# A change to a kernel

A Trainium2 kernel in Tile. Each change is traced through the code before it is run; then its result is given, and at the end why.

## The inputs

From the reference program:

~~~python
D_MODEL = 1024
BATCH = 1
SEQ = 512
DEPTH = 2
N_MIXERS = 2
EXPAND = 2
D_INNER = EXPAND * D_MODEL
M_HEADS = 4
M_HEAD_DIM = D_INNER // M_HEADS
CONV_WIDTH = 4
G_HEADS = 4
G_KEY_DIM = D_INNER // 2
G_KEY_HEAD = G_KEY_DIM // G_HEADS
G_VAL_HEAD = D_INNER // G_HEADS
G_GATE_RANK = 16
G_GATE_TAU = 16.0
G_IN_WIDTH = 2 * G_KEY_DIM + 2 * D_INNER + G_GATE_RANK
CHUNK = 64
NORM_EPS = 1e-6
N_MLSTM_LAYERS = (DEPTH + 1) // 2
N_GLA_LAYERS = DEPTH // 2
kernel_name = 'hybrid_mlstm_gla_sandwich'
_drawn_inputs = setup_inputs
def setup_inputs(seed: int = 0) -> dict:
    key = jax.random.key(seed)
    ks = jax.random.split(key, 24)
    nA, nB, E, D = N_MLSTM_LAYERS, N_GLA_LAYERS, D_INNER, D_MODEL
    def nrm(k, shape, scale=1.0):
        return jax.random.normal(k, shape, jnp.float32) * scale
    f_bias = jnp.linspace(3.0, 6.0, M_HEADS, dtype=jnp.float32)[None, :] + nrm(ks[10], (nA, M_HEADS), 0.1)
    i_bias = nrm(ks[11], (nA, M_HEADS), 0.1)
    return {
        'x': nrm(ks[0], (BATCH, SEQ, D)),
        'pre_norm_w': 1.0 + nrm(ks[1], (DEPTH, D), 0.02),
        'post_norm_w': 1.0 + nrm(ks[2], (DEPTH, D), 0.02),
        'm_w_in': nrm(ks[3], (nA, D, 2 * E), D ** -0.5),
        'm_conv_w': nrm(ks[4], (nA, CONV_WIDTH, E), CONV_WIDTH ** -0.5),
        'm_conv_b': nrm(ks[5], (nA, E), 0.02),
        'm_wq': nrm(ks[6], (nA, M_HEADS, M_HEAD_DIM, M_HEAD_DIM), M_HEAD_DIM ** -0.5),
        'm_wk': nrm(ks[7], (nA, M_HEADS, M_HEAD_DIM, M_HEAD_DIM), M_HEAD_DIM ** -0.5),
        'm_wv': nrm(ks[8], (nA, M_HEADS, M_HEAD_DIM, M_HEAD_DIM), M_HEAD_DIM ** -0.5),
        'm_w_gate': nrm(ks[9], (nA, 3 * E, 2 * M_HEADS), 0.1 * (3 * E) ** -0.5),
        'm_b_gate': jnp.concatenate([i_bias, f_bias], axis=-1),
        'm_norm_w': 1.0 + nrm(ks[12], (nA, E), 0.02),
        'm_skip': 1.0 + nrm(ks[13], (nA, E), 0.02),
        'm_w_out': nrm(ks[14], (nA, E, D), E ** -0.5),
        'g_w_in': nrm(ks[15], (nB, D, G_IN_WIDTH), D ** -0.5),
        'g_w_gate_up': nrm(ks[16], (nB, G_GATE_RANK, G_KEY_DIM), G_GATE_RANK ** -0.5),
        'g_b_gate': nrm(ks[17], (nB, G_KEY_DIM), 0.1),
        'g_norm_w': 1.0 + nrm(ks[18], (nB, E), 0.02),
        'g_w_out': nrm(ks[19], (nB, E, D), E ** -0.5),
    }
def setup_inputs(seed=0):
    import zlib
    import numpy as np
    out = dict(_drawn_inputs(seed))
    spreads = {}
    factors = {}
    for name, (base, spread) in spreads.items():
        noise = np.random.default_rng([zlib.crc32(name.encode()), seed]).standard_normal(out[name].shape)
        drawn = base * np.exp(spread * noise) if base else spread * noise
        out[name] = __import__('jax').numpy.asarray(drawn.astype(out[name].dtype))
    for name, factor in factors.items():
        out[name] = (out[name] * factor).astype(out[name].dtype)
    return out
~~~

## The kernel

This version passes the check below.

~~~python
from contextlib import ExitStack
import numpy as np
import concourse.bass as bass
import concourse.tile as tile
from concourse import mybir
from concourse._compat import with_exitstack
F32 = mybir.dt.float32
F32R = mybir.dt.float32r
I32 = mybir.dt.int32
AF = mybir.ActivationFunctionType
ALU = mybir.AluOpType
AX = mybir.AxisListType
P = 128
T = 512
D = 1024
E = 2048
KD = D // P
KE = E // P
NH = 4
HT = 4
EPS = 1e-6
NEG = -1.0e30
OFF = [0, 512, 896, 1152]
WID = [512, 384, 256, 128]
SW = 1280
PV_PRE = 0
PV_POST = 16
PV_CW = 32
PV_CB = 96
PV_MNW = 112
PV_SKIP = 128
PV_GB = 144
PV_GNW = 152
PV_BI = 168
PV_BF = 169
NPV = 170
MAX_HALF = 32.0
NT2 = 63
LA = 2
def exact_scores(nc, A, G, qraw, kraw, sq, masks, tmps, pss, mm, lvl_masks):
    for i in range(2):
        nc.sync.dma_start(masks[i], lvl_masks[i])
    e, sc = tmps
    for h in range(NH):
        nc.vector.memset(A[h], 0.0)
        for lv, half in enumerate([256, 128, 64, 32, 16, 8, 4, 2, 1, 0]):
            for i in range(2):
                g, q, k = (z[2 * h + i] for z in (G, qraw, kraw))
                if half == 0:
                    nc.vector.tensor_copy(sq[i], q)
                    nc.vector.tensor_copy(sq[2 + i], k)
                    continue
                gb = g.rearrange("p (b t) -> p b t", t=2 * half)
                nc.vector.tensor_sub(e.rearrange("p (b t) -> p b t", t=2 * half), gb,
                                     gb[:, :, half - 1:half].broadcast_to(list(gb.shape)))
                nc.scalar.activation(e, e, AF.Abs)
                nc.scalar.activation(e, e, AF.Exp, scale=-1.0 / 16)
                nc.vector.tensor_mul(sq[i], q, e)
                nc.vector.tensor_mul(sq[2 + i], k, e)
            if half >= P:
                for sb in range(4):
                    s0 = sb * P
                    if s0 % (2 * half) >= half:
                        continue
                    t0 = s0 - s0 % (2 * half) + half
                    ps = pss[sb % 2]
                    for i in range(2):
                        mm(ps[:, 0:half], sq[2 + i][:, s0:s0 + P], sq[i][:, t0:t0 + half], i == 0, i == 1)
                    a0 = OFF[sb] + t0 - s0
                    nc.scalar.mul(A[h][:, a0:a0 + half], ps[:, 0:half], 1.0 / 16)
                continue
            m = masks[(lv - 2) // 4][:, (lv - 2) % 4 * P:((lv - 2) % 4 + 1) * P]
            for sb in range(4):
                ps = pss[sb % 2]
                sl = slice(sb * P, (sb + 1) * P)
                for i in range(2):
                    mm(ps[:, 0:P], sq[2 + i][:, sl], sq[i][:, sl], i == 0, i == 1)
                nc.scalar.mul(sc[:, sl], ps[:, 0:P], 1.0 / 16)
                nc.vector.copy_predicated(A[h][:, OFF[sb]:OFF[sb] + P], m, sc[:, sl])
@with_exitstack
def tile_mlstm_gla(ctx, tc, xT, pvec, cst, wg, wgv, w_min, w_qk, w_v, w_mout,
                   w_gqk, w_gr, w_gu, w_gv, w_gz, w_gout, lvl_masks, outT):
    nc = tc.nc
    cp = ctx.enter_context(tc.tile_pool(name="cp", bufs=1))
    wp = ctx.enter_context(tc.tile_pool(name="wp", bufs=3))
    tp = ctx.enter_context(tc.tile_pool(name="tp", bufs=1))
    dp = ctx.enter_context(tc.tile_pool(name="dp", bufs=1, space=bass.MemoryType.DRAM))
    pp = ctx.enter_context(tc.tile_pool(name="pp", bufs=1, space=bass.MemoryType.PSUM))
    ctx.enter_context(tc.manual_schedule(engines={mybir.EngineType.PE, mybir.EngineType.Activation,
                                                  mybir.EngineType.DVE}))
    def t2(name, dt=F32):
        return tp.tile([P, T], dt, tag="t2", bufs=NT2, name=name)
    def t2s(name, n, dt=F32):
        return [t2(f"{name}{i}", dt) for i in range(n)]
    def t5(name, dt=F32):
        return tp.tile([P, SW], dt, tag="t5", bufs=7, name=name)
    def psum(name):
        return pp.tile([P, T], F32, tag="ps", bufs=8, name=name)
    def mm(out, lhsT, rhs, start, stop):
        nc.tensor.matmul(out, lhsT=lhsT, rhs=rhs, start=start, stop=stop)
    HALF = [slice(0, T // 2), slice(T // 2, T)]
    FULL = slice(0, T)
    table = [None]
    def use(name):
        if table[0] != name:
            nc.scalar.preload_act_table_set(name)
            table[0] = name
    LNEXP, SILU = "natural_log_exp_and_others", "silu_and_others"
    def split(hi, lo, src):
        nc.scalar.copy(hi, src)
        nc.vector.tensor_sub(lo, src, hi.bitcast(F32))
    jobs, laters, steps, spare = [], [], [], []
    def job(fn, *srcs, n=1, b=0, la=LA):
        jobs.append((fn, srcs, n, b, la))
    def later(k, fn):
        laters.append([k, fn])
    def load_raw(src):
        raw = wp.tile([P, 1024], F32, tag="raw", name="raw")
        nc.sync.dma_start(raw, src)
        return raw
    def split_chunk(raw, kind):
        if kind == "ring":
            hi = wp.tile([P, 1024], F32R, tag="whi", name="whi")
            lo = wp.tile([P, 1024], F32R, tag="wlo", name="wlo")
        elif kind == "keep":
            hi, lo = t5("khi", F32R)[:, 0:1024], t5("klo", F32R)[:, 0:1024]
        else:
            hi, lo = t2s("khi", 2, F32R), t2s("klo", 2, F32R)
            for i in range(2):
                split(hi[i], lo[i], raw[:, i * T:(i + 1) * T])
            return hi, lo
        split(hi, lo, raw)
        return [hi[:, 0:T], hi[:, T:]], [lo[:, 0:T], lo[:, T:]]
    def part(w, off, n):
        return w[off // T][:, off % T:off % T + n]
    def run_jobs():
        srcs = [x for j in jobs for x in j[1]]
        raws, ready, used = [], [], 0
        for fn, ss, n, b, la in jobs:
            used += len(ss)
            while len(ready) < min(used + la, len(srcs)):
                while len(raws) < min(len(ready) + 3, len(srcs)):
                    raws.append(load_raw(srcs[len(raws)][0]))
                i = len(ready)
                ready.append(split_chunk(raws[i], srcs[i][1]))
            due = [x for x in laters if x[0] <= 1]
            for x in laters:
                x[0] -= 1
            for x in due:
                laters.remove(x)
                x[1]()
            for _ in range(n):
                if steps:
                    steps.pop(0)()
            for _ in range(b):
                if spare:
                    spare.pop(0)()
            fn(*ready[used - len(ss):used])
        assert not steps and not laters and not spare
        jobs.clear()
    ring = lambda ap: (ap, "ring")
    keep = lambda ap: (ap, "keep")
    use(SILU)
    xt = t2s("x", KD)
    pv = cp.tile([P, NPV], F32, name="pv")
    nc.scalar.dma_start(pv, pvec)
    def col(i, rows=P):
        return pv[0:rows, i:i + 1]
    raw0 = [wp.tile([P, 1024], F32, tag="raw", name="raw") for _ in range(2)]
    cs = cp.tile([P, 4 * P + 20], F32, name="cs")
    def load_half(i, j):
        sl = slice(j * T, (j + 1) * T)
        nc.sync.dma_start(raw0[i][:, sl], w_min[i][:, sl])
    for k in range(KD):
        nc.sync.dma_start(xt[k], xT[k * P:(k + 1) * P])
        if k < 2:
            load_half(k, 0)
        elif k == 3:
            load_half(0, 1)
            load_half(1, 1)
    nc.sync.dma_start(cs, cst)
    ident = cs[:, 0:P]
    ones_f = cs[:, P:2 * P]
    selg = cs[:, 3 * P:4 * P]
    csr = cp.tile([P, 3 * P + 20], F32R, name="csr")
    ident_r = csr[:, 0:P]
    ones_r = csr[:, P:2 * P]
    mneg_r = csr[:, 2 * P:3 * P]
    sel_r = csr[:, 3 * P:3 * P + 20]
    epst = cp.tile([P, 1], F32, name="epst")
    nc.vector.memset(epst, EPS)
    tiny = cp.tile([P, 1], F32, name="tiny")
    nc.vector.memset(tiny, 1e-37)
    warm = t2("warm", F32R)
    nc.vector.memset(warm.bitcast(F32), 0.0)
    wps = psum("warm")
    for _ in range(9):
        mm(wps, warm[:, 0:P], warm, True, True)
    def rstd_of(acc, n, sl=FULL):
        ps = psum("ssq")[:, sl]
        mm(ps, ones_f, acc[:, sl], True, True)
        rs = t2("rs")
        use(LNEXP)
        nc.scalar.activation(rs[:, sl], ps, AF.Ln, bias=epst, scale=1.0 / n)
        nc.scalar.activation(rs[:, sl], rs[:, sl], AF.Exp, scale=-0.5)
        return rs
    def add_square(acc, src, sl=FULL, eng=nc.vector):
        sq = t2("sq")
        nc.scalar.square(sq[:, sl], src)
        if acc is None:
            return sq
        eng.tensor_add(acc[:, sl], acc[:, sl], sq[:, sl])
        return acc
    def proj(ps, chunk, rhi, rlo, start=True, stop=True, sl=FULL):
        whi, wlo = chunk
        n = len(rhi)
        for k in range(n):
            wh, wl = part(whi, k * P, P), part(wlo, k * P, P)
            mm(ps, wh, rhi[k][:, sl], start and k == 0, False)
            mm(ps, wh, rlo[k][:, sl], False, False)
            mm(ps, wl, rhi[k][:, sl], False, stop and k == n - 1)
    def natural(pss, chunk, base, lhi, llo, total):
        whi, wlo = chunk
        for kk in range(2):
            k = base + kk
            wh, wl = whi[kk], wlo[kk]
            for st in range(4):
                tb = slice(st * P, (st + 1) * P)
                mm(pss[st], lhi[k][:, tb], wh, k == 0, False)
                mm(pss[st], lhi[k][:, tb], wl, False, False)
                mm(pss[st], llo[k][:, tb], wh, False, k == total - 1)
    ghi, glo = t2s("ghi", KD, F32R), t2s("glo", KD, F32R)
    first = []
    fps = [psum(f"u0{i}") for i in range(2)]
    def first_mm(i, k):
        (whi, wlo), ps = first[i], fps[i]
        wh, wl = part(whi, k * P, P), part(wlo, k * P, P)
        mm(ps, wh, ghi[k], k == 0, False)
        mm(ps, wh, glo[k], False, False)
        mm(ps, wl, ghi[k], False, k == KD - 1)
    def split_half(raw, hl, i):
        sl = slice(i * T, (i + 1) * T)
        split(hl[0][:, sl], hl[1][:, sl], raw[:, sl])
    wfirst = [[wp.tile([P, 1024], F32R, tag=t, name=t) for t in ("whi", "wlo")] for _ in range(2)]
    first = [[[w[:, 0:T], w[:, T:]] for w in hl] for hl in wfirst]
    for k in range(KD):
        nc.scalar.activation(ghi[k], xt[k], AF.Identity, scale=col(PV_PRE + k))
        nc.vector.scalar_tensor_tensor(glo[k], xt[k], col(PV_PRE + k), ghi[k].bitcast(F32),
                                       op0=ALU.mult, op1=ALU.subtract)
        if k < 2:
            split_half(raw0[k], wfirst[k], 0)
        elif k == 3:
            for i in range(2):
                split_half(raw0[i], wfirst[i], 1)
        first_mm(0, k)
        if k:
            for kk in ((0, 1) if k == 1 else (k,)):
                first_mm(1, kk)
    nc.vector.tensor_copy(csr[:, 0:3 * P], cs[:, 0:3 * P])
    nc.vector.tensor_copy(csr[:, 3 * P:], cs[:, 4 * P:])
    wgs = t2("wgs")[:, 0:256].rearrange("p (a b) -> p a b", b=8)
    wgr = t2("wgr", F32R).rearrange("p (a b) -> p a b", b=16)
    nc.scalar.dma_start(wgs, wg)
    hhi, hlo = t2s("hhi", KD, F32R), t2s("hlo", KD, F32R)
    uc_d = dp.tile([KE, P, T], F32, name="uc_d")
    gacc = psum("gacc")
    gcount = [0]
    def gate_add(w, hi, lo):
        for r in (hi, lo):
            mm(gacc[0:16, :], w, r, gcount[0] == 0, False)
            gcount[0] += 1
    vg = cp.tile([P, NH, 4, 8], F32, name="vg")
    vmean = cp.tile([P, 4 * NH], F32, name="vmean")
    def v_gate_load(h, g):
        st["wv", h, g] = t2("wv")
        nc.sync.dma_start(st["wv", h, g], wgv[h, g:g + 1, :].broadcast_to([P, T]))
    def v_gate(h, g, i):
        j, w, o = t2("vp"), st["wv", h, g], vg[:, h, i, g:g + 1]
        if (g + i) % 2 and (h < NH - 1 or g < 4):
            nc.gpsimd.tensor_mul(j, V[h][i], w)
            later(2, lambda: nc.scalar.activation(j, j, AF.Copy, accum_out=o))
        else:
            nc.vector.scalar_tensor_tensor(j, V[h][i], 1.0, w, op0=ALU.mult, op1=ALU.mult, accum_out=o)
        if i == 3 and g + 4 < 8:
            v_gate_load(h, g + 4)
    def v_gates(h):
        for g in range(4):
            v_gate_load(h, g)
        spare.extend([lambda g=g, i=i: v_gate(h, g, i) for g in range(8) for i in range(4)])
    def v_gates_end():
        for h in range(1, NH):
            nc.vector.tensor_add(vg[:, 0], vg[:, 0], vg[:, h])
        for i in range(4):
            mm(gacc[0:8, i * P:(i + 1) * P], vg[:, 0, i, :], ident, False, i == 3)
    A = [None] * NH
    V = [None] * NH
    st = {}
    uh, ul, ch, cl, q, kq = ({} for _ in range(6))
    def u_split(n, src):
        uh[n], ul[n] = t2("uhi", F32R), t2("ulo", F32R)
        split(uh[n], ul[n], src)
    def u_conv(n, src):
        c = t2("conv")
        nc.scalar.activation(c, src, AF.Identity, bias=col(PV_CB + n), scale=col(PV_CW + 48 + n))
        for j in range(1, 4):
            nc.vector.scalar_tensor_tensor(c[:, j:], src[:, 0:T - j], col(PV_CW + 16 * (3 - j) + n),
                                           c[:, j:], op0=ALU.mult, op1=ALU.add)
        def act():
            uc = t2("uc")
            use(SILU)
            nc.scalar.activation(uc, c, AF.Silu)
            ch[n], cl[n] = t2("chi", F32R), t2("clo", F32R)
            split(ch[n], cl[n], uc)
            us = t2("us")
            nc.scalar.mul(us, uc, col(PV_SKIP + n))
            nc.sync.dma_start(uc_d[n], us)
        later(1, act)
    def u_scaled(ns, pss):
        us = t2s("u32", len(ns))
        for u, ps in zip(us, pss):
            nc.vector.tensor_mul(u, ps, st["rsx"])
        for n, u in zip(ns, us):
            u_split(n, u)
        steps.extend([lambda n=n, u=u: u_conv(n, u) for n, u in zip(ns, us)])
    def h_step(ks):
        hs = t2s("hf", len(ks))
        for k, hf in zip(ks, hs):
            nc.vector.scalar_tensor_tensor(hf, xt[k], col(PV_PRE + k), st["rsx"], op0=ALU.mult, op1=ALU.mult)
        for k, hf in zip(ks, hs):
            split(hhi[k], hlo[k], hf)
    def u_job(n):
        def run(chunk):
            ps = psum("u")
            if n < 4:
                proj(ps, chunk, ghi, glo)
                fps.append(ps)
            else:
                proj(ps, chunk, hhi, hlo)
                u_split(n, ps)
                u_conv(n, ps)
            if n == 2:
                acc = None
                for k in range(KD):
                    acc = add_square(acc, xt[k])
                st["accx"] = acc
            if n == 3:
                st["rsx"] = rstd_of(st["accx"], D)
                u_scaled(range(4), fps)
                steps.extend([lambda k=k: h_step((k, k + 1)) for k in range(0, KD, 2)])
        job(run, ring(w_min[n]), b=3)
    def v_evac(h, pss):
        V[h] = t2s(f"V{h}", 4)
        for i in range(4):
            nc.scalar.activation(V[h][i], pss[i], AF.Copy, accum_out=vmean[:, 4 * h + i:4 * h + i + 1])
        c = vmean[:, 4 * h:4 * h + 4]
        nc.vector.tensor_scalar_mul(c, c, -1.0 / T)
        v_gates(h)
    def v_job(h, c):
        def run(chunk):
            if c == 0:
                st["v"] = [psum("v") for _ in range(4)]
            pss = st["v"]
            natural(pss, chunk, 2 * c, [uh[4 * h + i] for i in range(4)], [ul[4 * h + i] for i in range(4)], 4)
            if c == 1:
                later(2 if h else 1, lambda: v_evac(h, pss))
        job(run, ring(w_v[2 * h + c]), n=1, b=4)
    def qk_job(h, which, c):
        d = (q, kq)[which]
        def run(chunk):
            whi, wlo = chunk
            for e in range(2):
                n = 4 * h + 2 * c + e
                ps = psum("qk")
                for k in range(4):
                    wh, wl = part(whi, k * 256 + e * P, P), part(wlo, k * 256 + e * P, P)
                    mm(ps, wh, ch[4 * h + k], k == 0, False)
                    mm(ps, wh, cl[4 * h + k], False, False)
                    mm(ps, wl, ch[4 * h + k], False, k == 3)
                d[n] = t2("qkh", F32R), t2("qkl", F32R)
                split(*d[n], ps)
            def gates():
                for e in range(2):
                    n = 4 * h + 2 * c + e
                    gate_add(wgr[:, 16 * which + n, :], *d[n])
            later(2 if h else 3, gates)
        job(run, ring(w_qk[which, 2 * h + c]), n=1, b=(1, 4, 4, 6)[h])
    def score(h):
        A[h] = t5(f"A{h}")
        for sb in range(4):
            ps = psum("sc")
            ts = slice(sb * P, T)
            sl = slice(sb * P, (sb + 1) * P)
            o = ps[:, 0:WID[sb]]
            for i in range(4):
                n = 4 * h + i
                mm(o, kq[n][0][:, sl], q[n][0][:, ts], i == 0, False)
                mm(o, kq[n][0][:, sl], q[n][1][:, ts], False, False)
                mm(o, kq[n][1][:, sl], q[n][0][:, ts], False, i == 3)
            nc.scalar.mul(A[h][:, OFF[sb]:OFF[sb] + WID[sb]], o, float(T) ** -0.5)
    zs = [None] * KE
    znext = [0]
    raw_z = []
    def z_job(n=1, b=0, early=False):
        i = znext[0]
        znext[0] += 1
        def run(chunk):
            ps = psum("z")
            proj(ps, chunk, *((ghi, glo) if early else (hhi, hlo)))
            def evac():
                zs[i] = t2(f"z{i}")
                if early:
                    nc.vector.tensor_mul(zs[i], ps, st["rsx"])
                else:
                    nc.scalar.copy(zs[i], ps)
                raw_z.append(i)
            later(1, evac)
        job(run, ring(w_min[16 + i]), n=n, b=b)
    def silu_z():
        use(SILU)
        for i in raw_z:
            nc.scalar.activation(zs[i], zs[i], AF.Silu)
        raw_z.clear()
    nc.scalar.copy(wgr[:, :, 0:8], wgs)
    nc.vector.tensor_sub(wgr[:, :, 8:16], wgs, wgr[:, :, 0:8].bitcast(F32))
    for h in range(NH):
        for i in range(4):
            if 4 * h + i >= 2:
                u_job(4 * h + i)
        if h == 0:
            for _ in range(2):
                z_job(n=2, early=True)
        for c in range(2):
            v_job(h, c)
        if h:
            job(lambda h=h: score(h - 1), b=8)
        for which in range(2):
            for c in range(2):
                qk_job(h, which, c)
    R16 = 16
    br = tp.tile([P, T], F32R, tag="br", name="br")
    ac = cp.tile([P, 4 * R16], F32, name="ac")
    g = {}
    def rows(name):
        g[name] = t2(name)[0:R16, :]
        return g[name]
    def gates1():
        v_gates_end()
        nc.vector.memset(br.bitcast(F32), 0.0)
        nc.vector.memset(rows("zr"), 0.0)
        nc.scalar.copy(rows("gs"), gacc[0:16, :])
    def gates2():
        ips, fps = psum("ips"), psum("fps")
        mm(fps[0:R16, :], selg[0:16, 16:32], g["gs"], True, True)
        mm(ips[0:R16, :], selg[0:16, 0:16], g["gs"], True, True)
        gi, ab, lf = rows("gi"), rows("ab"), rows("lf")
        nc.scalar.activation(ab, fps[0:R16, :], AF.Abs, bias=col(PV_BF, R16))
        nc.vector.tensor_scalar(lf, fps[0:R16, :], scalar1=col(PV_BF, R16), scalar2=0.0,
                                op0=ALU.add, op1=ALU.min)
        use(LNEXP)
        nc.scalar.activation(ab, ab, AF.Exp, scale=-1.0)
        nc.scalar.activation(ab, ab, AF.Ln, bias=1.0)
        nc.scalar.activation(gi, ips[0:R16, :], AF.Identity, bias=col(PV_BI, R16))
        nc.vector.tensor_sub(lf, lf, ab)
        mrow, fm, gl, ar, bb = (rows(n) for n in ("mrow", "fm", "gl", "ar", "bb"))
        nc.vector.tensor_tensor(fm.rearrange("p (b t) -> p b t", t=P), lf.rearrange("p (b t) -> p b t", t=P),
                                selg[0:R16, 32:36].unsqueeze(2).broadcast_to([R16, 4, P]), op=ALU.mult)
        nc.vector.tensor_tensor_scan(gl, fm, g["zr"], 0.0, op0=ALU.add, op1=ALU.add)
        nc.vector.tensor_sub(ar, gi, gl)
        nc.vector.tensor_tensor_scan(mrow, lf, gi, 0.0, op0=ALU.add, op1=ALU.max)
        nc.vector.tensor_scalar_max(mrow, mrow, 0.0)
        nc.vector.tensor_sub(bb, gl, mrow)
    def gates3():
        nc.scalar.copy(br[0:16, :], g["bb"])
        nc.scalar.copy(br[64:80, :], g["mrow"])
        nc.vector.tensor_sub(br[32:48, :], g["bb"], br[0:16, :].bitcast(F32))
        nc.vector.tensor_sub(br[96:112, :], g["mrow"], br[64:80, :].bitcast(F32))
        aps = psum("aps")
        for sb in range(4):
            nc.tensor.transpose(aps[:, sb * R16:(sb + 1) * R16], g["ar"][:, sb * P:(sb + 1) * P],
                                ident[0:R16, 0:R16])
        nc.vector.tensor_copy(ac, aps[:, 0:4 * R16])
    yhi, ylo = [None] * KE, [None] * KE
    S, VS, EM = {}, {}, {}
    def split_scores(h):
        S[h] = t5("shi", F32R), t5("slo", F32R)
        split(*S[h], A[h])
    W = {}
    def decay(h):
        use(LNEXP)
        W[h] = t5("w")
        for sb in range(4):
            ps = psum("dm")
            j = 4 * h + sb
            n = WID[sb]
            mm(ps[:, 0:n], sel_r[0:112, j:j + 1].broadcast_to([112, P]), br[0:112, sb * P:T], True, False)
            mm(ps[:, 0:P], ident_r, mneg_r, False, True)
            nc.scalar.activation(W[h][:, OFF[sb]:OFF[sb] + n], ps[:, 0:n], AF.Exp,
                                 bias=ac[:, sb * R16 + j:sb * R16 + j + 1])
        mps = psum("mps")
        mm(mps, sel_r[0:112, 16 + h:17 + h].broadcast_to([112, P]), br[0:112, :], True, True)
        EM[h] = t2("em")
        nc.scalar.activation(EM[h], mps, AF.Exp, scale=-1.0)
    def weigh(h):
        nc.vector.tensor_mul(A[h], A[h], W[h])
    def split_v(h):
        VS[h] = t2s("vhi", 4, F32R), t2s("vlo", 4, F32R)
        for i in range(4):
            hi, lo = VS[h][0][i], VS[h][1][i]
            vm = vmean[:, 4 * h + i:4 * h + i + 1]
            nc.scalar.activation(hi, V[h][i], AF.Identity, bias=vm)
            nc.vector.scalar_tensor_tensor(lo, V[h][i], vm, hi.bitcast(F32), op0=ALU.add, op1=ALU.subtract)
    def attend(ps, h, vt):
        vs = slice(vt * P, (vt + 1) * P)
        (shi, slo), (vhi, vlo) = S[h], VS[h]
        for sb in range(4):
            o = ps[:, sb * P:T]
            sl = slice(OFF[sb], OFF[sb] + WID[sb])
            mm(o, vhi[sb][:, vs], shi[:, sl], sb == 0, False)
            mm(o, vhi[sb][:, vs], slo[:, sl], False, False)
            mm(o, vlo[sb][:, vs], shi[:, sl], False, sb == 3)
    HC, ACC, E2, NUM = {}, {}, {}, {}
    def m_num(h):
        den = psum("den")
        shi, slo = S[h]
        for sb in range(4):
            sl = slice(OFF[sb], OFF[sb] + WID[sb])
            mm(den[:, sb * P:T], ones_r, shi[:, sl], sb == 0, False)
            mm(den[:, sb * P:T], ones_r, slo[:, sl], False, sb == 3)
        ad = t2("ad")
        nc.scalar.activation(ad, den, AF.Abs)
        nc.vector.tensor_max(ad, ad, EM[h])
        if steps:
            steps.pop(0)()
        NUM[h] = [psum("num") for _ in range(4)]
        sqs = []
        for vt in range(4):
            attend(NUM[h][vt], h, vt)
            sqs.append(t2("sq"))
            nc.scalar.square(sqs[vt], NUM[h][vt])
            if vt:
                nc.gpsimd.tensor_add(sqs[0], sqs[0], sqs[vt])
        ACC[h] = sqs[0]
        E2[h] = t2("e2")
        nc.scalar.activation(E2[h], ad, AF.Square, scale=EPS ** 0.5)
    def m_scale(h):
        HC[h] = t2s("hc", 4)
        for vt in range(4):
            n = 4 * h + vt
            nc.vector.scalar_tensor_tensor(HC[h][vt], NUM[h][vt], col(PV_MNW + n), zs[n], op0=ALU.mult, op1=ALU.mult)
    def load_uc(n):
        st["uc", n] = t2("ucr")
        nc.sync.dma_start(st["uc", n], uc_d[n])
    def m_skip(h):
        for vt in range(4):
            n = 4 * h + vt
            if vt < 2:
                load_uc(n + 2)
            nc.gpsimd.tensor_mul(zs[n], st["uc", n], zs[n])
    def m_rstd(h):
        ps = psum("ssq")
        mm(ps, ones_f, ACC[h], True, True)
        rs = t2("rs")
        use(LNEXP)
        nc.vector.scalar_tensor_tensor(rs, ps, 1.0 / T, E2[h], op0=ALU.mult, op1=ALU.add)
        nc.scalar.activation(rs, rs, AF.Ln, bias=tiny)
        nc.scalar.activation(rs, rs, AF.Exp, scale=-0.5)
        st["rs", h] = rs
    def g_rstd(h):
        st["rs", h] = rstd_of(ACC[h], T)
    def m_y(h, vts):
        for vt in vts:
            nc.vector.tensor_mul(HC[h][vt], HC[h][vt], st["rs", h])
        for vt in vts:
            nc.vector.tensor_add(HC[h][vt], HC[h][vt], zs[4 * h + vt])
    def y_split(h, vts):
        for vt in vts:
            n = 4 * h + vt
            yhi[n], ylo[n] = t2(f"yhi{n}", F32R), t2(f"ylo{n}", F32R)
            split(yhi[n], ylo[n], HC[h][vt])
    z_job(b=8)
    job(lambda: score(NH - 1))
    job(gates1)
    job(silu_z, n=0)
    z_job()
    job(silu_z, n=0)
    job(gates2)
    z_job()
    z_job()
    job(gates3)
    z_job()
    job(lambda: (decay(0), weigh(0), split_scores(0), split_v(0)))
    job(lambda: (load_uc(0), load_uc(1)), n=0)
    z_job()
    job(lambda: (decay(1), steps.extend([lambda: None, lambda: (weigh(1), split_scores(1))])))
    def head_steps(h):
        m_rstd(h)
        if h + 2 < NH:
            decay(h + 2)
        m_y(h, (0, 1))
        if h + 1 == NH:
            m_y(h, (2, 3))
            y_split(h, range(4))
        else:
            steps.extend([lambda: (split_v(h + 1), m_y(h, (2, 3)), silu_z(), load_uc(4 * h + 4), load_uc(4 * h + 5)),
                          lambda: None,
                          lambda: y_split(h, range(4))])
            if h + 2 < NH:
                steps.append(lambda: (weigh(h + 2), split_scores(h + 2)))
    OUT = {}
    NF = 3
    def out_full(layer, n, mid=None):
        def run(chunk):
            for half in range(2):
                OUT["ps", n, half] = psum("op")[:, HALF[half]]
                proj(OUT["ps", n, half], chunk, yhi[0:8], ylo[0:8], True, False, HALF[half])
                if mid and half == 0:
                    mid()
        job(run, ring((w_mout, w_gout)[layer][2 * n]))
    def out_job(layer, n, c, half, after=None):
        sl = HALF[half]
        def run(chunk):
            r = slice(8 * c, 8 * c + 8)
            if c == 0:
                OUT["ps", n, half] = psum("op")[:, sl]
            ps = OUT["ps", n, half]
            assert c == 0 or all(yhi[r])
            proj(ps, chunk, yhi[r], ylo[r], c == 0, c == 1, sl)
            if c == 1:
                if n == 0 and half == 0:
                    OUT["o"] = t2s("o", KD)
                OUT["acc", half] = add_square(OUT["acc", half] if n else None, ps, sl)
                nc.scalar.mul(OUT["o"][n][:, sl], ps, col(PV_POST + KD * layer + n))
            if after:
                after()
        job(run, ring((w_mout, w_gout)[layer][2 * n + c]))
    def residual(layer, half, src, done):
        sl = HALF[half]
        xr = {}
        def load(k):
            if k < KD:
                xr[k] = t2("xr")[:, sl]
                nc.sync.dma_start(xr[k], src(k)[:, sl])
        def rstd():
            OUT["rs", half] = rstd_of(OUT["acc", half], D, sl)
            load(0)
            load(1)
        def add(k):
            o = OUT["o"]
            if k < KD:
                nc.vector.tensor_mul(o[k][:, sl], o[k][:, sl], OUT["rs", half][:, sl])
            if k > 1:
                done(k - 2, o[k - 2][:, sl], sl)
            if 1 <= k <= KD:
                nc.vector.tensor_add(o[k - 1][:, sl], o[k - 1][:, sl], xr[k - 1])
                load(k + 1)
        return rstd, add
    def out_stage(layer, early, after_half, done=0, ahead=0):
        for n in range(done, NF):
            out_full(layer, n, early if n == done and not layer else None)
            if n == done and layer:
                job(early, n=0)
        for n in range(NF, NF + ahead):
            out_job(layer, n, 0, 0)
        for half in range(2):
            for n in range(KD):
                if n >= NF + ahead * (half == 0):
                    out_job(layer, n, 0, half)
                out_job(layer, n, 1, half, after_half if (n, half) == (0, 1) else None)
    for h in range(NH):
        job(lambda h=h: (m_num(h), m_scale(h), m_skip(h)), n=0)
        if h < NH - 1:
            z_job()
            job(lambda h=h: head_steps(h), n=0)
            for i in range((2, 3, 0)[h]):
                z_job(n=i < 2)
            if h == 2:
                for n in range(2):
                    out_full(0, n)
    x1_d = dp.tile([KD, P, T], F32, name="x1_d")
    ghi2, glo2 = [None] * KD, [None] * KD
    x_rows = lambda k: xT[k * P:(k + 1) * P]
    acc2 = {}
    def x1_done(k, x1, sl):
        if ghi2[k] is None:
            ghi2[k], glo2[k] = t2(f"g2h{k}", F32R), t2(f"g2l{k}", F32R)
        nc.scalar.activation(ghi2[k][:, sl], x1, AF.Identity, scale=col(PV_PRE + 8 + k))
        nc.vector.scalar_tensor_tensor(glo2[k][:, sl], x1, col(PV_PRE + 8 + k),
                                       ghi2[k][:, sl].bitcast(F32), op0=ALU.mult, op1=ALU.subtract)
        acc2[sl.start] = add_square(acc2.get(sl.start), x1, sl, nc.gpsimd)
        nc.sync.dma_start(x1_d[k][:, sl], x1)
    def after_half0():
        rstd, add = residual(0, 0, x_rows, x1_done)
        steps.append(rstd)
        steps.extend([lambda k=k: add(k) for k in range(KD + 2)])
    rstdB, addB = residual(0, 1, x_rows, x1_done)
    out_stage(0, lambda: (head_steps(NH - 1), steps.extend([lambda: None] * 4 + [lambda i=i: gla_weights(i // 2, i % 2) for i in range(4)])),
              after_half0, 2, 2)
    wrst, guw = [None] * 2, [None] * 2
    def gla_weights(i, part):
        if i + part == 0:
            wgrr = st["wgrr"] = t2("wgrr")[:, 0:128].rearrange("p (a b) -> p a b", b=16)
            nc.sync.dma_start(wgrr, w_gr)
            st["wg5"] = t5("wrst", F32R), t5("guw", F32R)
        wr, gw = st["wg5"]
        if part:
            gur = st["gur"]
            guw[i] = gw[:, T * i:T * (i + 1)]
            nc.scalar.copy(guw[i][0:96], gur[0:96])
            nc.vector.tensor_sub(guw[i][64:96], gur[64:96], guw[i][64:96].bitcast(F32))
            return
        wrst[i] = wr[:, 384 * i:384 * (i + 1)].rearrange("p (k a b c) -> p k a b c", k=4, a=3, b=2)
        gur = st["gur"] = t2("gur")
        for g6 in range(6):
            nc.sync.dma_start(gur[16 * g6:16 * (g6 + 1), :], w_gu[:, i * T:(i + 1) * T])
        for g3 in range(3):
            ws, wd = st["wgrr"][:, 4 * i:4 * i + 4, :], wrst[i]
            nc.scalar.copy(wd[:, :, g3, 0, :], ws)
            nc.vector.tensor_sub(wd[:, :, g3, 1, :], ws, wd[:, :, g3, 0, :].bitcast(F32))
    rst = tp.tile([96, T], F32R, tag="br", name="rst")
    rs1 = cp.tile([P, T], F32, name="rs1")
    rcol = cp.tile([P, 4], F32, name="rcol")
    def low_rank(half):
        sl = HALF[half]
        ps = psum("rps")[0:96, sl]
        for k in range(KD):
            lw = wrst[k // 4][:, k % 4].rearrange("p a b c -> p (a b c)")
            mm(ps, lw, ghi2[k][:, sl], k == 0, False)
            mm(ps, lw, glo2[k][:, sl], False, k == KD - 1)
        st["rps", half] = ps
    def low_rank_evac(half):
        sl = HALF[half]
        r = t2("r")[0:96, sl]
        nc.vector.tensor_mul(r, st["rps", half], rs1[0:96, sl])
        nc.scalar.copy(rst[:, sl], r)
        nc.vector.tensor_sub(rst[32:64, sl], r[32:64], rst[32:64, sl].bitcast(F32))
    def pre_rstd(half):
        sl = HALF[half]
        ps = psum("ssq")[:, sl]
        mm(ps, ones_f, acc2[sl.start][:, sl], True, True)
        use(LNEXP)
        nc.scalar.activation(rs1[:, sl], ps, AF.Ln, bias=epst, scale=1.0 / D)
        nc.scalar.activation(rs1[:, sl], rs1[:, sl], AF.Exp, scale=-0.5)
    def rstd_columns():
        ps = psum("rc")
        for i in range(4):
            nc.tensor.transpose(ps[:, i * P:(i + 1) * P], rs1[:, i * P:(i + 1) * P], ident)
        nc.vector.tensor_copy(rcol, ps.rearrange("p (a b) -> p a b", b=P)[:, :, 0])
    G = [None] * 8
    nref = cp.tile([P, 8], F32, name="nref")
    psc, nsc, pbi, nbi = (cp.tile([P, 8], F32, name=f"gx{i}") for i in range(4))
    def gate_up(j):
        ps = psum("gu")
        mm(ps, guw[j // 4][0:96, j % 4 * P:(j % 4 + 1) * P], rst, True, True)
        ax, mn = t2("ax"), t2("mn")
        nc.scalar.activation(ax, ps, AF.Abs, bias=col(PV_GB + j))
        nc.vector.tensor_scalar(mn, ps, scalar1=col(PV_GB + j), scalar2=0.0, op0=ALU.add, op1=ALU.min)
        use(LNEXP)
        nc.scalar.activation(ax, ax, AF.Exp, scale=-1.0)
        nc.scalar.activation(ax, ax, AF.Ln, bias=1.0)
        G[j] = t2(f"G{j}")
        gg = G[j]
        nc.vector.tensor_tensor_scan(gg, mn, ax, 0.0, op0=ALU.add, op1=ALU.subtract)
        c = slice(j, j + 1)
        nc.vector.tensor_scalar_mul(nref[:, c], gg[:, T - 1:T], -1.0 / 32.0)
        nc.vector.tensor_scalar(psc[:, c], nref[:, c], scalar1=MAX_HALF, scalar2=1.0 / 16.0,
                                op0=ALU.is_le, op1=ALU.mult)
        nc.vector.tensor_scalar_mul(nsc[:, c], psc[:, c], -1.0)
        nc.vector.tensor_scalar(pbi[:, c], psc[:, c], scalar1=nref[:, c], scalar2=16.0,
                                op0=ALU.mult, op1=ALU.mult)
        nc.vector.tensor_scalar_mul(nbi[:, c], pbi[:, c], -1.0)
    qraw, kraw = [None] * 8, [None] * 8
    sqk = [None] * 2
    def gqk(which, j, chunk, sl=FULL):
        raw = (qraw, kraw)[which]
        if raw[j] is None:
            raw[j] = t2("qkraw")
        ps = psum("gqk")[:, sl]
        proj(ps, chunk, ghi2, glo2, True, True, sl)
        return lambda: nc.vector.tensor_mul(raw[j][:, sl], ps, rs1[:, sl])
    def gscale(which, j):
        e = t2("e")
        use(LNEXP)
        if which == 0:
            nc.scalar.activation(e, G[j], AF.Exp, scale=psc[:, j:j + 1], bias=pbi[:, j:j + 1])
        else:
            nc.scalar.activation(e, G[j], AF.Exp, scale=nsc[:, j:j + 1], bias=nbi[:, j:j + 1])
        if j < 4 and sqk[j // 2] is None:
            sqk[j // 2] = t2s(f"sqk{j // 2}", 4)
        nc.vector.tensor_mul(sqk[j // 2 % 2][2 * which + j % 2], (qraw, kraw)[which][j], e)
    def gscore(h):
        sq = sqk[h % 2]
        A[h] = t5(f"GA{h}")
        for sb in range(4):
            ps = psum("gsc")
            o = ps[:, 0:WID[sb]]
            for i in range(2):
                mm(o, sq[2 + i][:, sb * P:(sb + 1) * P], sq[i][:, sb * P:T], i == 0, i == 1)
            nc.scalar.mul(A[h][:, OFF[sb]:OFF[sb] + WID[sb]], o, 1.0 / 16)
            d = A[h][:, OFF[sb]:OFF[sb] + P]
            nc.gpsimd.affine_select(d, d, pattern=[[1, P]], compare_op=ALU.is_ge, fill=0.0, base=0,
                                    channel_multiplier=-1)
    kept = {}
    def kept_a(w, j, kind, la=LA):
        def run(chunk):
            kept[w, j] = chunk
            later(1, gqk(w, j, chunk, HALF[0]))
        job(run, (w_gqk[w, j], kind), n=2, la=la)
    def kept_b(w, j):
        job(lambda: later(2, gqk(w, j, kept[w, j], HALF[1])))
    head = [(0, 0), (1, 0), (0, 1), (1, 1), (0, 2)]
    job(lambda: pre_rstd(0), n=0)
    kept_a(*head[0], "keep")
    job(lambda: (rstdB(), steps.extend([lambda k=k: addB(k) for k in range(KD + 2)])), n=0)
    kept_a(*head[1], "keep")
    kept_a(*head[2], "keep2")
    job(lambda: low_rank(0), n=2)
    kept_a(*head[3], "keep2", 1)
    kept_a(*head[4], "keep2", 0)
    job(lambda: low_rank_evac(0), n=8, la=0)
    job(lambda: low_rank(1), la=0)
    kept_b(*head[0])
    job(lambda: pre_rstd(1))
    job(lambda: low_rank_evac(1))
    kept_b(*head[1])
    kept_b(*head[2])
    job(lambda: gate_up(0))
    kept_b(*head[3])
    job(lambda: gate_up(1))
    kept_b(*head[4])
    job(rstd_columns)
    def full_qk(w, j, after):
        def run(chunk):
            ev = gqk(w, j, chunk)
            later(1, lambda: (ev(), after and after()))
        job(run, ring(w_gqk[w, j]))
    rest = [(w, j) for h in range(NH) for w, j in ((0, 2 * h), (1, 2 * h), (0, 2 * h + 1), (1, 2 * h + 1))
            if (w, j) not in head]
    todo = [lambda: gate_up(2), lambda: (gscale(0, 0), gscale(1, 0)), lambda: gate_up(3),
            lambda: (gscale(0, 1), gscale(1, 1))]
    for j in range(2, 8):
        if j + 2 < 8:
            todo.append(lambda j=j: gate_up(j + 2))
        if j % 2 == 0:
            todo.append(lambda j=j: gscore(j // 2 - 1))
        if j < 7:
            todo.append(lambda j=j: (gscale(0, j), gscale(1, j)))
    for i, (w, j) in enumerate(rest):
        a, b = len(todo) * i // len(rest), len(todo) * (i + 1) // len(rest)
        full_qk(w, j, lambda fs=todo[a:b]: [f() for f in fs])
    def gv_job(h, c):
        def run(chunk):
            if c == 0:
                st["gv", h] = [psum("gv") for _ in range(4)]
            pss = st["gv", h]
            natural(pss, chunk, 2 * c, ghi2, glo2, 8)
            if c == 3:
                def evac():
                    VS[h] = t2s("gvhi", 4, F32R), t2s("gvlo", 4, F32R)
                    for i in range(4):
                        hi, lo = VS[h][0][i], VS[h][1][i]
                        nc.scalar.activation(hi, pss[i], AF.Identity, scale=rcol[:, i:i + 1])
                        nc.vector.scalar_tensor_tensor(lo, pss[i], rcol[:, i:i + 1], hi.bitcast(F32),
                                                       op0=ALU.mult, op1=ALU.subtract)
                later(1, evac)
        job(run, ring(w_gv[h, c]))
    mx = cp.tile([P, 1], F32, name="mx")
    mx1 = cp.tile([1, 1], F32, name="mx1")
    wide = cp.tile([1, 1], I32, name="wide")
    def range_test():
        mxp = psum("mxp")
        nc.tensor.transpose(mxp[0:1, 0:P], mx, ident)
        nc.vector.reduce_max(mx1, mxp[0:1, 0:P], axis=AX.X)
        nc.vector.tensor_scalar(wide, mx1, scalar1=MAX_HALF, scalar2=None, op0=ALU.is_gt)
    def branch():
        pss = [psum("lv") for _ in range(2)]
        for ps in pss:
            nc.vector.memset(ps[:, 0:1], 0.0)
        flag = nc.values_load(wide[0:1, 0:1], min_val=0, max_val=1)
        with tc.If(flag):
            exact_scores(nc, A, G, qraw, kraw, sqk[0], [t.bitcast(I32) for t in sqk[1][0:2]], sqk[1][2:4],
                         pss, mm, lvl_masks)
        table[0] = None
    def g_att(h):
        pt = t2s("pt", 4)
        acc = None
        for vt in range(4):
            n = 4 * h + vt
            ps = psum("o")
            attend(ps, h, vt)
            nc.vector.scalar_tensor_tensor(pt[vt], ps, col(PV_GNW + n), zs[n], op0=ALU.mult, op1=ALU.mult)
            acc = add_square(acc, ps)
        HC[h], ACC[h] = pt, acc
    def g_y(h, vt):
        n = 4 * h + vt
        y = HC[h][vt]
        nc.vector.tensor_mul(y, y, st["rs", h])
        if vt:
            y_split(h, [vt - 1])
        if vt == 3:
            y_split(h, [3])
    def gz_job(n):
        def run(chunk):
            ps = psum("gz")
            proj(ps, chunk, ghi2, glo2)
            zs[n] = t2(f"gz{n}")
            nc.vector.tensor_mul(zs[n], ps, rs1)
            def act():
                use(SILU)
                nc.scalar.activation(zs[n], zs[n], AF.Silu)
            later(1, act)
        job(run, ring(w_gz[n]))
    job(lambda: nc.vector.reduce_max(mx, nref, axis=AX.X), n=0)
    gz_job(0)
    job(lambda: (range_test(), gscale(0, 7), gscale(1, 7)))
    gz_job(1)
    job(lambda: gscore(NH - 1))
    gz_job(2)
    job(branch)
    gz_job(3)
    for c in range(4):
        gv_job(0, c)
    job(lambda: split_scores(0))
    for h in range(NH):
        if h + 1 < NH:
            for c in range(4):
                gv_job(h + 1, c)
        job(lambda h=h: g_att(h))
        if h + 1 < NH:
            gz_job(4 * h + 4)
            job(lambda h=h: (g_rstd(h), split_scores(h + 1)), n=0)
            for i in range(1, 4):
                gz_job(4 * h + 4 + i)
                job(lambda h=h, i=i: (g_y(h, i - 1), g_y(h, 3) if i == 3 else None))
    def early1():
        g_rstd(NH - 1)
        steps.extend([lambda v=v: (g_y(NH - 1, v), g_y(NH - 1, v + 1)) for v in (0, 2)])
    def x_done(k, x, sl):
        nc.sync.dma_start(outT[k * P:(k + 1) * P, sl], x)
    x1_rows = lambda k: x1_d[k]
    def after_half1():
        rstd, add = residual(1, 0, x1_rows, x_done)
        steps.append(rstd)
        steps.extend([lambda k=k: add(k) for k in range(KD + 2)])
    out_stage(1, early1, after_half1)
    last_rstd, last_add = residual(1, 1, x1_rows, x_done)
    job(lambda: (last_rstd(), [last_add(k) for k in range(KD + 2)]), n=11)
    run_jobs()
def _host(inputs):
    a = {k: np.ascontiguousarray(np.asarray(v)) for k, v in inputs.items()}
    cc = np.ascontiguousarray
    out = {}
    out["xT"] = cc(a["x"].reshape(T, D).T)
    pm = lambda v: v.reshape(-1, P).T
    c1 = lambda v: np.concatenate([np.repeat(v, 4), np.zeros(P - 16, np.float32)])[:, None]
    bg = a["m_b_gate"].reshape(8)
    out["pvec"] = cc(np.concatenate([
        pm(a["pre_norm_w"]), pm(a["post_norm_w"]), pm(a["m_conv_w"]), pm(a["m_conv_b"]),
        pm(a["m_norm_w"]), pm(a["m_skip"]), pm(a["g_b_gate"]), pm(a["g_norm_w"]),
        c1(bg[:4]), c1(bg[4:])], axis=1))
    cst = np.zeros((P, 4 * P + 20), np.float32)
    cst[:, 0:P] = np.eye(P)
    cst[:, P:2 * P] = 1.0
    s, t = np.meshgrid(np.arange(P), np.arange(P), indexing="ij")
    cst[:, 2 * P:3 * P] = np.where(t < s, NEG, 0.0)
    for h in range(4):
        for sb in range(4):
            j = 4 * h + sb
            for base in (0, 8):
                cst[base + h, 3 * P + j] = 1.0
                cst[base + 4 + h, 3 * P + 16 + j] = 1.0
            cst[j, 3 * P + 32:3 * P + 36] = (np.arange(4) >= sb)
            cst[j, 4 * P + j] = 1.0
            cst[32 + j, 4 * P + j] = 1.0
        cst[64 + 4 * h, 4 * P + 16 + h] = 1.0
        cst[96 + 4 * h, 4 * P + 16 + h] = 1.0
    out["cst"] = cst
    mg = a["m_w_gate"].reshape(48, P, 8)
    out["wg"] = cc(mg[:32].transpose(1, 0, 2))
    out["wgv"] = cc(a["m_w_gate"].reshape(3, 4, 512, 8)[2].transpose(0, 2, 1))
    wv = a["m_wv"].reshape(4, 512, 512)
    colc = lambda w, kt, n: cc(w.reshape(kt, P, w.shape[1] // n, n).transpose(2, 1, 0, 3).reshape(-1, P, kt * n))
    rowc = lambda w: cc(w.reshape(w.shape[0] // 256, 2, P, w.shape[1]).transpose(0, 2, 1, 3).reshape(-1, P, 1024))
    out["w_min"] = colc(a["m_w_in"].reshape(D, 2 * E), 8, P)
    out["w_qk"] = np.stack([np.concatenate([colc(a[n].reshape(4, 512, 512)[h], 4, 256) for h in range(4)])
                            for n in ("m_wq", "m_wk")])
    out["w_v"] = np.concatenate([rowc(wv[h]) for h in range(4)])
    outc = lambda w: cc(w.reshape(2, 8, P, 8, P).transpose(3, 0, 2, 1, 4).reshape(16, P, 1024))
    out["w_mout"] = outc(a["m_w_out"].reshape(E, D))
    gw = a["g_w_in"].reshape(D, 6160)
    out["w_gqk"] = np.stack([colc(gw[:, 0:1024], 8, P), colc(gw[:, 1024:2048], 8, P)])
    out["w_gr"] = cc(gw[:, 6144:].reshape(8, P, 16).transpose(1, 0, 2))
    out["w_gu"] = cc(a["g_w_gate_up"].reshape(16, 1024))
    out["w_gv"] = np.stack([rowc(cc(gw[:, 2048 + 512 * h:2048 + 512 * (h + 1)])) for h in range(4)])
    out["w_gz"] = colc(gw[:, 4096:6144], 8, P)
    out["w_gout"] = outc(a["g_w_out"].reshape(E, D))
    lm = np.zeros((8, P, P), np.int32)
    for i, half in enumerate([64, 32, 16, 8, 4, 2, 1]):
        lm[i] = (s // (2 * half) == t // (2 * half)) & (s % (2 * half) < half) & (t % (2 * half) >= half)
    lm[7] = s == t
    out["lvl_masks"] = lm.reshape(2, 4, P, P).transpose(0, 2, 1, 3).reshape(2, P, 4 * P)
    return {k: cc(v) for k, v in out.items()}
_INS = ["xT", "pvec", "cst", "wg", "wgv", "w_min", "w_qk", "w_v", "w_mout",
        "w_gqk", "w_gr", "w_gu", "w_gv", "w_gz", "w_gout", "lvl_masks"]
def kernel(**inputs):
    import concourse.bacc as bacc
    from concourse.bass_utils import run_bass_kernel_spmd
    host = _host(inputs)
    nc = bacc.Bacc("TRN2", target_bir_lowering=False, num_devices=1)
    arrays, args = {}, []
    for name in _INS:
        arr = host[name]
        arrays[f"in_{name}"] = arr
        args.append(nc.dram_tensor(f"in_{name}", arr.shape, mybir.dt.from_np(arr.dtype), kind="ExternalInput").ap())
    args.append(nc.dram_tensor("out_dram", (D, T), F32, kind="ExternalOutput").ap())
    with tile.TileContext(nc) as tc:
        tile_mlstm_gla(tc, *args)
    r = run_bass_kernel_spmd(nc, [arrays], core_ids=[0])
    return np.ascontiguousarray(r.results[0]["out_dram"].T).reshape(1, T, D)
~~~

## The check

Each version is built for the chip and then run in the instruction-level simulator with its race detector on. The run must end, and the outputs must be finite and agree with the reference within bounds. A version can fail by a data race, a semaphore race, a deadlock, NaN or inf, wrong values, a read of memory that it has not written, or a refusal by the build. The simulator fills memory that was never written with NaN and refuses most reads of bytes that still belong to an earlier tile. Tile gives a tile its slot at its first write; tiles of one tag take their slots in the order in which the code first writes them, while other ready work may be reordered; a deadlock over slots is found when the kernel is built.

## Change 1, to the kernel above

~~~diff
--- before.py
+++ after.py
@@ -35,8 +35,8 @@
 PV_BF = 169
 NPV = 170
 MAX_HALF = 32.0
-NT2 = 63
-LA = 2
+NT2 = 59
+LA = 3
 def exact_scores(nc, A, G, qraw, kraw, sq, masks, tmps, pss, mm, lvl_masks):
     for i in range(2):
         nc.sync.dma_start(masks[i], lvl_masks[i])
@@ -120,8 +120,8 @@
         return raw
     def split_chunk(raw, kind):
         if kind == "ring":
-            hi = wp.tile([P, 1024], F32R, tag="whi", name="whi")
-            lo = wp.tile([P, 1024], F32R, tag="wlo", name="wlo")
+            hi = wp.tile([P, 1024], F32R, tag="whi", bufs=4, name="whi")
+            lo = wp.tile([P, 1024], F32R, tag="wlo", bufs=4, name="wlo")
         elif kind == "keep":
             hi, lo = t5("khi", F32R)[:, 0:1024], t5("klo", F32R)[:, 0:1024]
         else:
@@ -241,7 +241,7 @@
     def split_half(raw, hl, i):
         sl = slice(i * T, (i + 1) * T)
         split(hl[0][:, sl], hl[1][:, sl], raw[:, sl])
-    wfirst = [[wp.tile([P, 1024], F32R, tag=t, name=t) for t in ("whi", "wlo")] for _ in range(2)]
+    wfirst = [[wp.tile([P, 1024], F32R, tag=t, bufs=4, name=t) for t in ("whi", "wlo")] for _ in range(2)]
     first = [[[w[:, 0:T], w[:, T:]] for w in hl] for hl in wfirst]
     for k in range(KD):
         nc.scalar.activation(ghi[k], xt[k], AF.Identity, scale=col(PV_PRE + k))
@@ -272,7 +272,9 @@
     vg = cp.tile([P, NH, 4, 8], F32, name="vg")
     vmean = cp.tile([P, 4 * NH], F32, name="vmean")
     def v_gate_load(h, g):
-        st["wv", h, g] = t2("wv")
+        if g < 2 and h == 0:
+            st["wv5", g] = t5("wv")
+        st["wv", h, g] = st["wv5", g // 2 % 2][:, g % 2 * T:(g % 2 + 1) * T]
         nc.sync.dma_start(st["wv", h, g], wgv[h, g:g + 1, :].broadcast_to([P, T]))
     def v_gate(h, g, i):
         j, w, o = t2("vp"), st["wv", h, g], vg[:, h, i, g:g + 1]
@@ -284,7 +286,7 @@
         if i == 3 and g + 4 < 8:
             v_gate_load(h, g + 4)
     def v_gates(h):
-        for g in range(4):
+        for g in (0, 1, 2, 3):
             v_gate_load(h, g)
         spare.extend([lambda g=g, i=i: v_gate(h, g, i) for g in range(8) for i in range(4)])
     def v_gates_end():
@@ -343,6 +345,8 @@
                 for k in range(KD):
                     acc = add_square(acc, xt[k])
                 st["accx"] = acc
+                nc.scalar.copy(wgr[:, :, 0:8], wgs)
+                nc.vector.tensor_sub(wgr[:, :, 8:16], wgs, wgr[:, :, 0:8].bitcast(F32))
             if n == 3:
                 st["rsx"] = rstd_of(st["accx"], D)
                 u_scaled(range(4), fps)
@@ -420,8 +424,6 @@
         for i in raw_z:
             nc.scalar.activation(zs[i], zs[i], AF.Silu)
         raw_z.clear()
-    nc.scalar.copy(wgr[:, :, 0:8], wgs)
-    nc.vector.tensor_sub(wgr[:, :, 8:16], wgs, wgr[:, :, 0:8].bitcast(F32))
     for h in range(NH):
         for i in range(4):
             if 4 * h + i >= 2:
~~~

### Trace

1. The diff by hunk.
 - `NT2` goes 63 to 59 (tag t2, 2048 B slots) and `LA` goes 2 to 3.
 - Ring tags whi and wlo get `bufs=4`, in `split_chunk` and in `wfirst`.
 - `v_gate_load` places its broadcast rows in halves of two t5 tiles instead of one t2 tile per g.
 - `v_gates` loops over a literal tuple with the same four values.
 - The two writes of `wgr` move into the run of `u_job(2)`.
 - The old writes of `wgr` before the job list go.

2. Space. t2 falls by 4 × 2048 = 8192 B per partition. whi and wlo each gain one slot of 4096 B, so 8192 B. The total is unchanged, and the build does not run out of SBUF through this.

3. Ring depth. While a job with chunk c runs, chunks up to c+3 have been split, which makes four live. Chunk c+3 takes the slot of c-1, whose matmuls are already issued. `raws` stays at `len(ready) + 3`, which needs three raw slots, as the pool has. This closes.

4. `wgr`. The first job is `u_job(2)`. The first reader is `gate_add` in the `gates` of the qk jobs of head 0, much later. `wgs` is filled by `nc.scalar.dma_start(wgs, wg)` before that. Writer precedes reader under the same names.

5. t5 views. At h=0, g=0 creates `wv5` 0 and g=1 creates `wv5` 1. The index `g // 2 % 2` gives 0,0,1,1,0,0,1,1, and g=1 uses columns 512:1024 of tile 0. g=4 reuses the half of g=0, and its load follows `i == 3` of g=0. All stays within 1280 columns.

6. Does head h+1 overwrite rows that head h still has to read? Each head queues 32 gate steps.
 - Head 0: `v_evac` at the first qk job, then pops 4×1, 4×3, 4, 4, 8 = 32. `later(2, ...)` puts `v_evac(1)` in the job after the score job, when `spare` is empty.
 - Heads 1 and 2: 16 + 12 + 4 = 32 before the next.
 - Head 3: 24 + 8 = 32.
 No row is overwritten early in code order, and Tile orders the DMA after the earlier readers.

7. t5 slots. Two wv5 tiles plus A0 to A3 make six of seven. wv5 dies at `z_job(b=8)`, before `decay(0)`. In the later region, two weight tiles and four khi/klo tiles make six. This closes.

8. t2 slots, where four are gone. Is the relief at the tightest place really four? The old wv rows held four slots only while g ≤ 4 was running. Late in a head fewer rows were live. The tight place to try is `u_job(15)`, head 3, with V of three heads and q/k of head 2 alive.
 Gate steps since `v_evac(2)`: qk jobs 0-15, `u_job(12)` 16-18, `u_job(13)` 19-21, `u_job(14)` 22-24, `u_job(15)` 25-27. After them only g=7 remains, so the old version held one wv slot here, not four.

9. Live t2 tiles when `u_job(15)` reaches `u_split(15, ps)`:
 - hhi, hlo: 16 (later z jobs read them).
 - wgr: 1. zs[0], zs[1]: 2.
 - V[0..2]: 12 (`split_v` reads them).
 - q and kq of head 2: 16, until `score(2)`.
 - ch, cl of 12, 13, 14: 6, since `act` of 14 ran at the start of this job.
 - uhi, ulo of 12, 13, 14: 6.
 That is 59 before any temporary.

10. Step 9 counts in code order, but engines may run ahead of one another, so 59 alone proves no cycle. TensorE, in its own order, can go past `u_job(15)` into `v_job(3, 0)`. Its chunk is already split by the lookahead. `natural` with base 0 reads only u 12 and 13, so those four tiles can go: 55. `v_job(3, 1)` reads index 2 and 3, that is u 14 and 15, high and low, and `score(2)` stands behind it on TensorE. Nothing more of q/k can be freed before ulo(15) exists.

11. Temporaries. `v_gate` with `(g + i) % 2` odd writes `j` on GpSimd and reads it by `later(2, ...)` on ScalarE. From `u_job(14)`: index 22 (g=5, i=2). From `u_job(15)`: 25 (6,1) and 27 (6,3). All three are pending, because their ScalarE reads come no earlier than the start of `v_job(3, 0)` in code. Live: 55 + 3 = 58.

12. `u_split(15)`: uhi takes slot 59 and ulo needs a 60th. Who could release one?
 - The three vp tiles: their readers are ScalarE instructions after `u_conv(15)`'s `activation(c, ...)`. That activation writes a t2 tile first written after ulo, so it also waits for a slot. ScalarE is in the `manual_schedule` set, so the code order holds.
 - uhi/ulo 14, 15: read by `v_job(3, 1)`, which needs ulo(15).
 - q/k of head 2: `score(2)`, behind `v_job(3, 1)` on TensorE.
 - ch/cl: the qk jobs of head 3, later still. hhi/hlo, V, zs, wgr: later still.
 The wait is closed on itself.

13. The same point with the old numbers: 60 + 1 for wv g=7 = 61, conv makes 62, within 63. ulo(15) is written, `v_job(3, 1)` runs and u 14, 15 go. The disagreement with the old constant is resolved: the old version had room there, the new one is one slot short.

14. Remaining place, output stage of layer 0 at `(7, 0)` of half 1: y 32, o 8, ghi2/glo2 16, acc2, acc and sq, which is 59. It fits exactly and adds no earlier fault.

15. Forecast: the t5 halves, ring and `wgr` move hold. The cut of t2 by four removes more than the wv rows occupied at `u_job(15)`. A cycle over t2 slots between VectorE, ScalarE and TensorE is expected on any schedule that keeps the fixed orders, found at build. The risk to this forecast is a miscount by one.

Verdict before the run: it deadlocks (chance of passing: 24 in 100).

### Result

The version passed the check.

## Why change 1 passed

A near version deadlocked:

~~~text
DeadlockException: Deadlock detected!
Tile us_2157 (needed by I-2158, InstActivation from kernel.py::315) is waiting for a slot of tag 't2' of pool 'tp' (bufs=57); all of that tag's slots are held by V00_596, V01_597, V02_598, V03_599, V10_1206, V11_1207, V12_1208, V13_1209, V20_1808, V21_1809, V22_1810, V23_1811, chi_2097, chi_2153, clo_2098, clo_2154, hhi0_214, hhi1_215, hhi2_216, hhi3_217, hhi4_218, hhi5_219, hhi6_220, hhi7_221, hlo0_222, hlo1_223, hlo2_224, hlo3_225, hlo4_226, hlo5_227, hlo6_228, hlo7_229, qkh_1848, qkh_1865, qkh_1898, qkh_1915, qkh_1954, qkh_1971, qkh_2010, qkh_2027, qkl_1849, qkl_1866, qkl_1899, qkl_1916, qk [cut]
[cut]
~~~

From that version to this one:

~~~diff
--- before.py
+++ after.py
@@ -36,5 +36,5 @@
 NPV = 170
 MAX_HALF = 32.0
-NT2 = 57
+NT2 = 59
 LA = 3
 def exact_scores(nc, A, G, qraw, kraw, sq, masks, tmps, pss, mm, lvl_masks):
@@ -273,5 +273,7 @@
     vmean = cp.tile([P, 4 * NH], F32, name="vmean")
     def v_gate_load(h, g):
-        st["wv", h, g] = t2("wv")
+        if g < 2 and h == 0:
+            st["wv5", g] = t5("wv")
+        st["wv", h, g] = st["wv5", g // 2 % 2][:, g % 2 * T:(g % 2 + 1) * T]
         nc.sync.dma_start(st["wv", h, g], wgv[h, g:g + 1, :].broadcast_to([P, T]))
     def v_gate(h, g, i):
@@ -285,5 +287,5 @@
             v_gate_load(h, g + 4)
     def v_gates(h):
-        for g in range(4):
+        for g in (0, 1, 2, 3):
             v_gate_load(h, g)
         spare.extend([lambda g=g, i=i: v_gate(h, g, i) for g in range(8) for i in range(4)])
~~~

The tightest place is the t2 pool in head 3's u jobs. Deciding rule: with all slots held, a t2 tile waits until all accesses of some holder, reads and writes, have finished.

In the near version the tile waiting is `us_2157`, for u 13 (two chi/clo pairs are held, 12 and 13), in `act` at the start of `u_job(14)`. The visible names give V 12, ch/cl 4, hhi/hlo 16 and qkh 8. With qkl taken as 8 too, that is 48. The list is cut, so the rest is recounted from code: wgr 1, zs 2, uc 1, the vp tiles of gate steps 19 and 20, and the wv rows of g = 5, 6, 7. Sum 57, equal to `bufs=57`. The u 12 and 13 tiles are already gone through `v_job(3, 0)`. The vp readers stand behind `us` on ScalarE, so the vp tiles free no slot.

`st["wv", h, g] = st["wv5", g // 2 % 2][...]` moves the three rows to t5, leaving 54 and `us` as 55 of 59.

At `u_job(15)` the count is 53 lasting tiles, three vp, uhi and ulo: 58 of 59. The conv tile makes 59, and u 15 frees two once `v_job(3, 1)` runs. Tag t5 holds two wv5 tiles plus A0 to A3, six of seven.

On a chip. No chip run of this version is shown, and a pass in the simulator leaves that open.

The trace in hindsight. Steps 10 and 12 went wrong: "uhi/ulo 14, 15: read by `v_job(3, 1)`, which needs ulo(15)". That treats the job as one unit. `natural` runs `for kk in range(2)` outside `for st in range(4)`, so with base 2 every matmul on u 14 comes before the first on u 15. TensorE's order therefore frees uhi and ulo of 14 while ulo(15) is still unwritten, if its chunk and PSUM are ready. The chunk is split at the start of `u_job(14)`, and the four "v" banks were taken by `v_job(3, 0)`. The base is 53, not 55, and ulo(15) is the 58th tile, not the 60th.

Step 11's total is therefore 56, not 58, and the "one slot short" of step 13 and the cycle forecast in step 15 fall with it. Step 13's old figures are two too high for the same reason. Step 8 counted one wv row at `u_job(15)`, which is right there, but did not visit `act` for u 13, where three rows are live and the near version stopped. Step 14's total of 59 is asserted without an itemised release order; no run shows that figure.

To carry over. When a change cuts a tag's slots, count each candidate tile's release at its last access (for a matmul operand its last reading matmul, following the inner loop order), and repeat the count at every first write around the peak, not only at one job.
